# A change to a kernel

A Trainium2 kernel in raw Bass. Each change is traced through the code before it is run; then its result is given, and at the end why.

## The inputs

From the reference program:

~~~python
D_MODEL = 1024
BATCH = 1
SEQ = 512
DEPTH = 2
DEC_BATCH = 1
DEC_SEQ = 32
PAST_LEN = 1024
CHUNK = 64
Q_BLOCK = 128
N_MEM = 256
EPS = 1e-6
NEG_BIG = -1e30
EXP_CLIP = 80.0
FOX_HEADS = 8
FOX_DIM = 64
FOX_BIAS_INIT = 2.0
MLA_HEADS = 4
MLA_Q_RANK = 384
MLA_KV_RANK = 256
MLA_NOPE = 128
MLA_ROPE = 64
MLA_V = 128
ROPE_THETA = 10000.0
HG_HEADS = 4
HG_DK = 128
HG_DV = 128
X_HEADS = 4
X_DIM = 128
D_FF = 4 * D_MODEL
N_BRANCH = 3
BRANCH_W = 512
IN_SIZES = (FOX_HEADS * FOX_DIM, FOX_HEADS * FOX_DIM, FOX_HEADS * FOX_DIM, FOX_HEADS,
            MLA_Q_RANK, MLA_KV_RANK, MLA_ROPE,
            HG_HEADS * HG_DK, HG_HEADS * HG_DK, HG_HEADS * HG_DV, HG_HEADS * HG_DV,
            D_MODEL, D_MODEL, D_MODEL)
D_IN = sum(IN_SIZES)
kernel_name = 'hybrid_streaming_encoder_step'
~~~

The reference program's inputs, by name, type and shape:

~~~text
x_prompt: float32 [1, 512, 1024]
x_sample: float32 [1, 32, 1024]
cache_fox_k: float32 [2, 1, 1024, 8, 64]
cache_fox_v: float32 [2, 1, 1024, 8, 64]
cache_fox_logf: float32 [2, 1, 1024, 8]
cache_mla_ckv: float32 [2, 1, 1024, 256]
cache_mla_kpe: float32 [2, 1, 1024, 64]
state_hgrn: float32 [2, 1, 4, 128, 128]
cache_mem_k: float32 [2, 1, 256, 4, 128]
cache_mem_v: float32 [2, 1, 256, 4, 128]
mem_prompt: float32 [1, 256, 1024]
w_in: float32 [2, 1024, 7368]
b_fox: float32 [2, 8]
g_mla_q: float32 [2, 384]
w_mla_uq: float32 [2, 384, 768]
g_mla_kv: float32 [2, 256]
w_mla_ukv: float32 [2, 256, 1024]
g_hgrn_out: float32 [2, 128]
lb_hgrn: float32 [2, 512]
w_branch: float32 [2, 3, 512, 1024]
w_out: float32 [2, 1024, 1024]
w_xq: float32 [2, 1024, 512]
w_mem_k: float32 [2, 1024, 512]
w_mem_v: float32 [2, 1024, 512]
w_xo: float32 [2, 512, 1024]
w_up: float32 [2, 1024, 4096]
w_down: float32 [2, 4096, 1024]
g_norm: float32 [2, 6, 1024]
~~~

## The kernel

This version passes the check below. Parts that the changes do not touch are left out, as marked.

~~~python
from contextlib import ExitStack
import numpy as np
import concourse.bass as bass
from concourse import mybir
F32 = mybir.dt.float32
F32R = mybir.dt.float32r
U8 = mybir.dt.uint8
ALU = mybir.AluOpType
ACT = mybir.ActivationFunctionType
AX = mybir.AxisListType
P = 128
D_MODEL, SEQ, DEPTH, DEC_SEQ, PAST_LEN = 1024, 512, 2, 32, 1024
CHUNK, N_MEM, EPS, NEG_BIG, EXP_CLIP = 64, 256, 1e-6, -1e30, 80.0
FOX_HEADS, FOX_DIM = 8, 64
MLA_HEADS, MLA_Q_RANK, MLA_KV_RANK, MLA_NOPE, MLA_ROPE, MLA_V = 4, 384, 256, 128, 64, 128
# ... lines 16 to 19 left out
NT = SEQ + DEC_SEQ
HALF = NT // 2
TB = SEQ // P
KT = D_MODEL // P
MT = MLA_KV_RANK // P
# ... lines 25 to 27 left out
CACHED = PAST_LEN + DEC_SEQ
# ... lines 29 to 40 left out
K_HEAD = K_SEL + 256
K_END = K_HEAD + FOX_HEADS
V_NORM, V_CQ, V_CKV, V_HG, V_LB, V_ROWS = 0, 48, 51, 53, 54, 62
# ... lines 44 to 49 stand in the diff
    def __init__(self):
        self.fills, self.uses, self.of, self.layer = {}, {}, {}, None
    def add(self, bank, name, parts=1):
# ... lines 53 to 58 left out
GATES = {
    ("fox", -1): (0, 0), ("fox", 1): (0, 1), ("fox", 3): (0, 2), (("foxs", 0), "S"): (0, 3), (("foxs", 0), "PV"): (0, 4),
    (("foxs", 1), "S"): (0, 5), (("foxs", 1), "PV"): (0, 6), ("fox", "feat"): (0, 7),
    "kpe": (1, 0), "qpe": (1, 1), "rot": (1, 2), ("mla", -1): (1, 3), ("mla", 1): (1, 4), ("mlas", "S"): (1, 5),
    ("mlas", "PV"): (1, 6), ("mla", "feat"): (1, 7),
    "hi": (2, 0), "hi 2": (2, 1), "kd": (2, 6), "hg": (2, 7)}
# ... lines 65 to 80 left out
        kind = ("memk", "memv")[i // 4]
# ... lines 82 to 99 left out
SLOTS = weight_slots()
# ... lines 101 to 116 left out
def plan_layer(t, count, layer):
# ... lines 118 to 131 left out
        for tb in range(TB + 1):
            tr((kind, "tok", tb))
    def gate(at):
        if at in GATES:
# ... lines 136 to 149 left out
    def sample(kind, banks=("A0", "A1", "T"), batches=3):
# ... lines 151 to 172 left out
    for tb in range(TB + 1):
# ... lines 174 to 204 left out
    for tb in range(TB):
# ... lines 206 to 215 left out
        for lv in range(NL):
# ... lines 217 to 234 left out
    for kind in ("memk", "memv"):
# ... lines 236 to 265 left out
def hybrid_encoder(nc, A, O):
    with ExitStack() as ctx:
        def sb(name, shape, dt=F32):
# ... lines 269 to 285 left out
        masks = sb("level_masks", [P, NL, P], U8)
# ... lines 287 to 298 left out
        M = alternatives(
            4 * RW,
            [("U", [P, KT, NT], F32)],
            [("fk_s", [DEC_SEQ, 512], F32), ("fo_tok", [P, TB, 512], F32), ("ncums", [FOX_HEADS, CACHED], F32),
             ("ncum_parts", [P, SEQ], F32R)])
        m_area = sb("m_area", [P, RW])
        R = alternatives(
# ... lines 306 to 308 left out
            [("y_tok", [P, TB, D_MODEL], F32), ("ys_tok", [DEC_SEQ, D_MODEL], F32)],
            [("fvT", [P, 4, NT], F32)],
            [("fKc", [P, CB, 256], F32), ("fKT", [P, 2, PAST_LEN], F32), ("fVc", [P, CB, 256], F32),
# ... lines 312 to 321 stand in the diff
        )
        r_area = sb("r_area", [P, 2 * RW])
        S = alternatives(
            None,
            [("x_tok", [P, TB, D_MODEL], F32), ("xs_tok", [DEC_SEQ, D_MODEL], F32), ("mask32", [P, NL, P], F32)],
            [("fq", [P, FOX_HEADS, NT], F32), ("fk", [P, 4, NT], F32), ("fv_tok", [P, TB, 512], F32),
             ("fv_s", [DEC_SEQ, 512], F32), ("fk_tok", [P, TB, 512], F32),
             ("foS", [P, 4, DEC_SEQ], F32), ("fq_new", [P, FOX_HEADS, DEC_SEQ], F32),
             ("flogT", [FOX_HEADS, NT], F32), ("flogf", [P, TB + 1, FOX_HEADS], F32), ("clogf", [P, CB, FOX_HEADS], F32)],
            [("ckv", [P, MT, NT], F32), ("wukv", [P, MT, 1024], F32),
             ("qn", [P, 4, NT], F32), ("qpe", [P, 2, NT], F32), ("kn", [P, 4, SEQ], F32),
             ("vm", [P, TB, 512], F32), ("ckv_s", [DEC_SEQ, 512], F32), ("moS", [P, 4, DEC_SEQ], F32),
             ("mo_tok", [P, TB, 512], F32)],
            [("z0", [P, MT, NT], F32), ("z2", [P, MT, 1024], F32),
             ("z3", [P, 4, NT], F32), ("z4", [P, 2, NT], F32), ("msP", [P, CACHED], F32),
             ("msPT", [P, CB + 1, P], F32)],
            [("z5", [P, MT, NT], F32), ("z7", [P, MT, 1024], F32),
             ("z8", [P, 4, NT], F32), ("z9", [P, 2, NT], F32),
# ... lines 340 to 346 stand in the diff
             ("mk_tok", [P, MB, 512], F32), ("mv_tok", [P, MB, 512], F32),
             ("xoS", [P, 4, DEC_SEQ], F32), ("xsK", [P, MB, 512], F32), ("xsV", [P, MB, 512], F32),
             ("xsKT", [P, 4, N_MEM], F32)],
# ... lines 350 to 361 left out
        SCORES = psum[:, 4:7, :].rearrange("p a b -> p (a b)")
# ... lines 363 to 373 left out
        x_ready, cqn_ready, rope_ready = sem("x_ready"), sem("cqn_ready"), sem("rope_ready")
        row_max, sample_probs, o_hi_ready = sem("row_max"), sem("sample_probs"), sem("o_hi_ready")
# ... lines 376 to 379 left out
        zeros_ready = sem("zeros_ready")
# ... lines 381 to 387 left out
        NORMS = [KT, QT, MT, KT, KT, KT, KT, KT]
        SQ0 = [sum(NORMS[:k]) for k in range(len(NORMS))]
        PE_SUMS = (0, 4, 6)
        UNITS = [(0, slice(0, HALF)), (0, slice(HALF, NT))] + [(t, slice(0, NT)) for t in range(1, KT)]
# ... lines 392 to 397 left out
        layer_now = [None]
        VECS = 5 * 16
# ... lines 400 to 406 stand in the diff
            (zeros_ready, 4), (sigmoid_ready, 4 + 3 * KT), (r_hi_ready, 4 + MLP_GROUPS * KT),
            (r_lo_ready, 4 + MLP_GROUPS * KT), (DMA["vecs"], VECS), (DMA["columns"], 32), (DMA["state"], 16), (DMA["foxc"], 64),
# ... lines 409 to 411 left out
        def since(s, n):
            return n + layer_now[0] * next(per for of, per in PER_LAYER if of is s)
# ... lines 414 to 427 left out
        def bank_of(name):
            return BANK[turn(name)[0]]
        def one_bank(bank):
            return bank[:, 0, :] if len(bank.shape) == 3 else bank
        def fill_sem(name):
            return FILLED[turn(name)[0]]
        def empty_sem(name):
            return EMPTIED[turn(name)[0]]
        def gT(c0, c1, l=None):
            return gT_both[:, layer_now[0] if l is None else l, c0:c1]
# ... lines 438 to 447 left out
        def g_tile(name, rows=P):
# ... lines 449 to 453 left out
        SCALE = {"fox": 1.0, "mla": (MLA_NOPE + MLA_ROPE) ** -0.5, "x": X_DIM ** -0.5}
# ... lines 455 to 471 left out
        def load_slot(sp, l, s):
            matrix, row, kt, col, cols, _ = SLOTS[s]
# ... lines 474 to 528 left out
        def level_view(tile, lv):
            w = 2 * LEVELS[lv]
            return tile[:, 0:SEQ if w > DEC_SEQ else NT].rearrange("p (b w) -> p b w", w=w)
        def hg_difference(eng, i):
            h, lv = i // len(LEVELS), i % len(LEVELS)
            half = LEVELS[lv]
            e, w = level_view(S["hE"][:, i % 2, :], lv), level_view(S["hf"][:, h, :], lv)
            eng.tensor_tensor(e, w, w[:, :, half - 1:half].to_broadcast(list(e.shape)), ALU.subtract) \
                .then_inc(hl_diff, 1)
        def pool_hgrn(pool, l):
            emptied(pool, ("br", 1, KT - 1)), emptied(pool, ("br", 1, KT - 2))
            nc.gpsimd.memset(R["hAT"][:, :, :, :], 0.0).then_inc(zeros_ready, 1)
            nc.gpsimd.memset(R["hATs"][:, :, :], 0.0).then_inc(zeros_ready, 1)
            split_slot(pool, l, SLOT_OF["gate", 2, HG_GATE])
            pool.wait_ge(hz_vector, since(hz_vector, 1 + 3 * HG_HEADS))
            nc.gpsimd.memset(eg[:, :, :], 0.0).then_inc(zeros_ready, 1)
            nc.gpsimd.memset(acc_rs[:, :, :], 0.0).then_inc(zeros_ready, 1)
            for i in range(2, HG_HEADS * len(LEVELS)):
                pool.wait_ge(hl_scaled, since(hl_scaled, i - 1))
# ... lines 548 to 564 left out
        def gemm(pe, name, hi, lo, cols=(0, NT), wait_h=None, wait_r=None):
            G = bank_free(pe, name)
            whi, wlo = slot_weights(pe, name)
            kt = whi.shape[1]
            n = cols[1] - cols[0]
            parts = [(0, HALF), (HALF, NT)] if n == NT else [cols]
# ... lines 571 to 573 left out
            for k, a in order:
                c0, c1 = parts[a]
# ... lines 576 to 619 left out
        def half_product(pe, name, a, hi, lo):
# ... lines 621 to 623 left out
            for k in range(KT):
                pe.matmul(dst, whi[:, k, :], hi[:, k, c], start=k == 0, stop=False)
                pe.matmul(dst, whi[:, k, :], lo[:, k, c], start=False, stop=False)
                last = pe.matmul(dst, wlo[:, k, :], hi[:, k, c], start=False, stop=k == KT - 1)
            last.then_inc(fill_sem((name, a)), 1)
        def third_product(pe, name, hi, lo):
            for a in range(2):
                half_product(pe, name, a, hi, lo)
# ... lines 632 to 634 left out
        def stat(pe, k):
# ... lines 636 to 642 left out
            if not whole:
                pe.wait_ge(square_ready, since(square_ready, SQ0[k] + KT))
                for a in range(2):
                    pe.matmul(bank_of(("stat", k, a))[:, 0:HALF], ones, SQUARES[k][:, KT - 1, a * HALF:(a + 1) * HALF],
                              start=False, stop=True).then_inc(fill_sem(("stat", k, a)), 1)
        def transposes(pe, name, pieces):
            bank = one_bank(bank_free(pe, name))
            for tile, at in pieces:
                rows, cols = tile.shape[0], tile.shape[1]
                last = pe.transpose(bank[0:cols, at:at + rows], tile, ident[0:rows, 0:rows])
            last.then_inc(fill_sem(name), 1)
        def vector_transposes(pe, l):
            pe.wait_ge(DMA["vecs"], VECS * (l + 1))
# ... lines 656 to 662 stand in the diff
                    rows = tile.shape[0]
                    last = pe.transpose(bank[0:c1 - c0, at:at + rows], tile[:, c0:c1], ident[0:rows, 0:rows])
                    at += rows
                last.then_inc(fill_sem((kind, "tok", tb)), 1)
        def attention(pe, kind, scores, values, dv, prepare):
            units = prompt_units(HEADS[kind])
            for i in range(len(units) + 3):
                if i < len(units):
                    qb, h = units[i]
                    dst = bank_free(pe, (kind, "S", i))[:, 0:keys(kind, qb)]
                    scores(pe, qb, h, dst).then_inc(fill_sem((kind, "S", i)), 1)
# ... lines 674 to 678 left out
                if i >= 3:
                    u = i - 3
                    qb, h = units[u]
                    emptied(pe, (kind, "PT", u))
                    name = (kind, "O", qb)
                    dst = bank_free(pe, name) if h == 0 else bank_of(name)
                    nb = keys(kind, qb) // P
# ... lines 686 to 692 left out
        def sample_transposes(pe, kind, n_keys):
            Ps, _ = SBUF_P[kind]
            pe.wait_ge(sample_probs, since(sample_probs, SPROB[kind]))
            for j, b0 in enumerate(range(0, n_keys, 512)):
                blocks = [(Ps[:, b:min(b + P, n_keys)], b - b0) for b in range(b0, min(b0 + 512, n_keys), P)]
                bank = bank_free(pe, (kind, "PT", j))
                for tile, at in blocks:
                    cols = tile.shape[1]
# ... lines 701 to 733 left out
        def pe_fox(pe):
# ... lines 735 to 746 left out
            for tb in range(TB + 1):
                c0, c1 = (P * tb, P * tb + P) if tb < TB else (SEQ, NT)
# ... lines 749 to 777 left out
            for g in range(2):
# ... lines 779 to 781 left out
                for bank, c0, c1 in chunks(("A0", "A1", "T")):
# ... lines 783 to 785 left out
                    for f in range(2):
                        k = R["fKT"][:, f, c0:c1] if c0 < PAST_LEN else fk[:, 2 * g + f, SEQ:NT]
                        q = S["fq_new"][:, :, :].rearrange("p h n -> p (h n)")
                        q = q[:, 64 * (2 * g + f):64 * (2 * g + f) + 64]
                        last = pe.matmul(dst[64 * f:64 * f + 64, 0:c1 - c0], q, k,
                                         start=False, stop=True, skip_group_check=True)
                    last.then_inc(fill_sem((kind, "S", bank)), 1)
# ... lines 793 to 799 left out
                for f in range(2):
# ... lines 801 to 805 left out
                    last = pe.matmul(out, S["fv_s"][:, c:c + P], PTs[0:DEC_SEQ, CB, 64 * f:64 * f + 64],
# ... lines 807 to 813 left out
                name = ("rot", j, a)
                pe.matmul(bank_free(pe, name)[:, 0:HALF], cst[:, K_ROT:K_ROT + P], tile[:, a * HALF:(a + 1) * HALF],
                          start=True, stop=True).then_inc(fill_sem(name), 1)
# ... lines 817 to 822 stand in the diff
                gemm(pe, ("ckv", n), h_hi, h_lo)
                if n == 0:
                    stat(pe, 1)
            gemm(pe, ("kpe", 0), h_hi, h_lo)
            gate_product(pe, "kpe")
            stat(pe, 2)
            emptied(pe, ("kpe", 0))
            rot(pe, 0, kpe)
            pe.wait_ge(cqn_ready, since(cqn_ready, 1))
            pe.wait_ge(DMA["wuq"], since(DMA["wuq"], 32 * QT))
            for n in range(6):
                name = ("qn", n) if n < 4 else ("qpe", n - 4)
                G = bank_free(pe, name)
                for a in range(2):
                    for k in range(QT):
                        w = S["wuqn"][:, k, n, :] if n < 4 else \
                            S["wuqp"][:, k, 2 * (n - 4):2 * (n - 4) + 2, :].rearrange("p a b -> p (a b)")
                        last = pe.matmul(G[:, a, 0:HALF], w, cq[:, k, a * HALF:(a + 1) * HALF],
                                         start=k == 0, stop=k == QT - 1)
                last.then_inc(fill_sem(name), 1)
            gate_product(pe, "qpe")
            emptied(pe, ("qpe", 0))
            rot(pe, 1, qpe[:, 0, :])
# ... lines 846 to 852 stand in the diff
                G = bank_free(pe, ("kn", h))
                for c in range(MT):
                    last = pe.matmul(G[:, 0, :], wukv[:, c, 256 * h:256 * h + P], ckv[:, c, 0:SEQ],
                                     start=c == 0, stop=c == MT - 1)
                last.then_inc(fill_sem(("kn", h)), 1)
            for tb in range(TB):
                G = bank_free(pe, ("vm", tb))
                for c in range(MT):
                    wv = wukv[:, c, :].rearrange("p (h t d) -> p h t d", h=4, t=2)[:, :, 1, :]
                    last = pe.matmul(G[:, 0, :].rearrange("p (h d) -> p h d", h=4), ckv[:, c, P * tb:P * tb + P], wv,
                                     start=c == 0, stop=c == MT - 1)
                last.then_inc(fill_sem(("vm", tb)), 1)
# ... lines 865 to 873 stand in the diff
                if kind == "ckvT":
                    c, half = name[2] // 2, name[2] % 2
                    if name[2] == 0:
                        pe.wait_ge(DMA["mlac"], since(DMA["mlac"], 48))
                    transposes(pe, name, [(R["ckvc"][:, 4 * half + b, P * c:P * c + P], P * b) for b in range(4)])
                elif kind == "kpeT":
# ... lines 880 to 882 left out
                else:
                    emptied(pe, ("mlas", "wukT", 0)), emptied(pe, ("mlas", "wukT", 1))
                    dst = one_bank(bank_free(pe, name))
                    for c in range(MT):
                        for h in range(4):
                            last = pe.matmul(dst[:, P * c + 32 * h:P * c + 32 * h + 32],
                                             R["wukT"][:, h, P * c:P * c + P], qn[:, h, SEQ:NT], start=True, stop=True)
# ... lines 890 to 892 left out
            for bank, c0, c1 in chunks(("A0", "A1", "T")):
                dst = bank_free(pe, ("mlas", "S", bank))
                old = c0 < PAST_LEN
                for c in range(MT):
                    k = R["ckvT"][:, c, c0:c1] if old else ckv[:, c, SEQ:NT]
# ... lines 898 to 904 stand in the diff
            gate_product(pe, ("mlas", "S"))
            sample_transposes(pe, "mlas", CACHED)
            dst = bank_free(pe, ("mlas", "PV"))
            for c in range(MT):
# ... lines 909 to 911 left out
                last = pe.matmul(dst[:, P * c:P * c + P], S["ckv_s"][:, P * c:P * c + P],
                                 S["msPT"][0:DEC_SEQ, CB, :], start=False, stop=True)
# ... lines 914 to 917 left out
            for h in range(4):
                for c in range(MT):
                    last = pe.matmul(dst[:, 32 * h:32 * h + 32], wukv[:, c, 256 * h + P:256 * h + 2 * P],
                                     R["lat"][:, c, 32 * h:32 * h + 32], start=c == 0, stop=c == MT - 1)
# ... lines 922 to 924 left out
        def pe_hgrn(pe):
            hq, lc, hk = S["hq"], S["hf"], S["hk"]
            for kind in ("hf", "hg", "hq", "hi"):
                for n in range(4):
                    gemm(pe, (kind, n), h_hi, h_lo)
            gate_product(pe, "hi"), gate_product(pe, "hi 2")
            emptied(pe, ("hi", 3)), emptied(pe, ("hi", 2))
            tokens(pe, "hi", [R["hviT"][:, n, :] for n in range(4)])
            emptied(pe, ("hi", "tok", TB)), emptied(pe, ("hi", "tok", TB - 1))
            def products(h, lv):
                name = ("hgA", h, lv)
                G = bank_free(pe, name)
# ... lines 937 to 942 left out
                    q, k = hq[:, h, :], hk[:, h, :]
                for tb in range(TB):
# ... lines 945 to 951 stand in the diff
                dst = bank_free(pe, ("hg", "U", h))
                for tb in range(TB):
                    last = pe.matmul(dst[:, P * tb:P * tb + P], R["hkdT"][:, tb, :], S["hv"][:, tb, P * h:P * h + P],
# ... lines 955 to 961 stand in the diff
                emptied(pe, ("hg", "U", h))
                dst = bank_free(pe, ("hg", "O", h))
                for tb in range(TB):
                    out = dst[:, P * tb:P * tb + P]
                    last = pe.matmul(out, R["hAT"][:, h % 2, tb, :], S["hv"][:, tb, P * h:P * h + P],
# ... lines 967 to 969 left out
                                         start=False, stop=True)
                last.then_inc(fill_sem(("hg", "O", h)), 1)
# ... lines 972 to 978 stand in the diff
            for h in range(HG_HEADS + 1):
                for lv in range(NL):
# ... lines 981 to 987 left out
                        half_product(pe, ("gate", 2, HG_GATE + h), HG_GATE_AT.index(lv), h_hi, h_lo)
                if h < HG_HEADS:
# ... lines 990 to 996 stand in the diff
            for f in range(4):
                emptied(pe, ("hg", "O", f)), emptied(pe, ("hg", "Os", f))
                name = ("hg", "feat", f)
                G = bank_free(pe, name)
                for tb in range(TB):
                    pe.transpose(G[:, 0, P * tb:P * tb + P], R["ho_tok"][:, tb, P * f:P * f + P], ident)
                pe.transpose(G[:, 1, 0:DEC_SEQ], S["ho_s"][:, P * f:P * f + P], ident[0:DEC_SEQ, 0:DEC_SEQ]) \
                    .then_inc(fill_sem(name), 1)
            branch(pe, 2)
        def pe_layer(pe):
# ... lines 1007 to 1023 left out
            def scores(pe, qb, h, dst):
                return pe.matmul(dst, xq[:, h, P * qb:P * qb + P], S["mkT"][:, h, :], start=True, stop=True)
# ... lines 1026 to 1061 left out
        def act_code():
            n = [0]
            def chain(ins):
                ins.then_inc(scalar_chain, 1)
# ... lines 1066 to 1068 left out
            copy = nc.scalar.copy
# ... lines 1070 to 1084 left out
            def h_high(act):
                for t in range(KT):
                    act.wait_ge(h32_ready, since(h32_ready, t + 1))
                    copy(h_hi[:, t, :], U[:, t, :]).then_inc(h_hi_ready, 1)
# ... lines 1089 to 1097 left out
            def evacuate(act, name, out):
                filled(act, name)
                copy(out, g_tile(name, out.shape[0])).then_inc(empty_sem(name), 1)
            def square_and_keep(act, name, sq_tile, keep):
                filled(act, name)
                nc.scalar.activation(both(sq_tile), g_tile(name), ACT.Square).then_inc(square_ready, 1)
                copy(both(keep), g_tile(name)).then_inc(empty_sem(name), 1)
            def keep_prepared(act, name):
# ... lines 1106 to 1119 left out
                copy(out, bank).then_inc(empty_sem(name), 1)
            def attention(act, kind):
                units = prompt_units(HEADS[kind])
                for i in range(len(units) + 3):
                    if 2 <= i <= len(units) + 1:
# ... lines 1125 to 1127 left out
                        if u >= 2:
                            qb, h = units[u - 2]
# ... lines 1130 to 1132 left out
                    if i < len(units):
                        nk = keys(kind, units[i][0])
                        act.wait_ge(row_max, since(row_max, RMAX[kind] + i + 1))
                        exp(eg[:, i % 2, 0:nk], bank_of((kind, "S", i))[:, 0:nk], bias=negmax[:, i:i + 1],
                            scale=SCALE[kind], accum_out=rsum[:, i:i + 1]).then_inc(empty_sem((kind, "S", i)), 1)
# ... lines 1138 to 1143 left out
            def sample(act, kind, n_keys, o_out, prepared=()):
                Ps, PTs = SBUF_P[kind]
                act.wait_ge(row_max, since(row_max, RMAX[kind] + 1))
                for j, c0 in enumerate(range(0, n_keys, 512)):
                    c1 = min(c0 + 512, n_keys)
# ... lines 1149 to 1155 left out
                for j, c0 in enumerate(range(0, n_keys, 512)):
# ... lines 1157 to 1162 left out
                    else:
                        copy(PTs[0:DEC_SEQ, 4 * j, :], bank_of(name)[0:DEC_SEQ, 0:P]).then_inc(empty_sem(name), 1)
                name = (kind, "PV")
                filled(act, name)
                if kind[0] == "foxs":
                    pv = bank_of(name)[:, 0:P].rearrange("p (f j n) -> p f j n", f=2, j=2)
                    chain(copy(o_out[0:64], pv[0:64, :, 0, :]))
                    copy(o_out[64:P], pv[64:P, :, 1, :]).then_inc(empty_sem(name), 1)
# ... lines 1171 to 1174 left out
            def o_high(act, kind):
                copy(r_hi[:, 0:4, SEQ:NT], O_S[kind][:, :, :]).then_inc(o_hi_ready, 1)
                for f in range(4):
                    name = (kind, "feat", f)
                    filled(act, name)
                    copy(r_hi[:, f, 0:SEQ], bank_of(name)).then_inc(o_hi_ready, 1)
            def memory_high(act, j):
                name = ("memT", j)
                filled(act, name)
                copy(S["m_hi"][:, 2 * j:2 * j + 2, :], bank_of(name).rearrange("p (f n) -> p f n", f=2)) \
                    .then_inc(o_hi_ready, 1)
# ... lines 1186 to 1192 left out
            def memory_keep(act, at):
                for i in MEMORY_AT.get(at, ()):
# ... lines 1195 to 1197 left out
                    copy(tile[:, name[1], :], bank_of(name)[:, 0, 0:N_MEM]).then_inc(empty_sem(name), 1)
# ... lines 1199 to 1201 left out
            def store(act, name, l, prompt, sample, key="out"):
                if prompt is not None:
# ... lines 1204 to 1206 left out
                    act.dma_start(dst.rearrange("(b p) c -> p b c", p=P), prompt).then_inc(DMA[key], 16)
                if sample is not None:
# ... lines 1209 to 1211 left out
                    act.dma_start(dst, sample).then_inc(DMA[key], 16)
# ... lines 1213 to 1260 left out
            def act_mla(act, l):
# ... lines 1262 to 1280 left out
                for kind, tile in (("kn", S["kn"]), ("vm", S["vm"])):
                    for m in range(4):
                        filled(act, (kind, m))
                        copy(tile[:, m, :], bank_of((kind, m))[:, 0, :]).then_inc(empty_sem((kind, m)), 1)
# ... lines 1285 to 1299 left out
            def act_hgrn(act, l):
# ... lines 1301 to 1305 left out
                def other(kind, m):
                    if kind == "hq":
                        evacuate(act, ("hq", m), both(S["hq"][:, m, :]))
                    elif kind == "hi":
                        if m == 0:
                            emptied(act, ("br", 1, KT - 1)), emptied(act, ("br", 1, KT - 2))
                        evacuate(act, ("hi", m), both(R["hviT"][:, m, :]))
                    else:
                        sigmoid(act, ("hg", m), S["hg"][:, m, :])
                others = [(kind, m) for kind in ("hg", "hq", "hi") for m in range(4)]
# ... lines 1316 to 1331 left out
                def keep_kd(h):
                    name = ("hg", "kdT", h)
                    filled(act, name)
                    copy(R["hkdT"][:, :, :], bank_of(name).rearrange("p (b c) -> p b c", b=TB)) \
# ... lines 1336 to 1342 stand in the diff
                        [(bank_of(new)[0:DEC_SEQ, 0:P], DEC_SEQ)]
                def output_squares(h):
                    filled(act, ("hg", "O", h)), filled(act, ("hg", "Os", h))
                    for tb, (o, rows) in enumerate(output_blocks(h)):
                        chain(nc.scalar.activation(R["hsq"][0:rows, :], o, ACT.Square,
                                                   accum_out=small[0:rows, tb:tb + 1]))
                        wait_chain(act)
                def output_scales(h):
                    for func, kw in ((ACT.Ln, lambda r: dict(bias=eps[0:r, 0:1], scale=1.0 / HG_DIM)),
                                     (ACT.Exp, lambda r: dict(scale=-0.5))):
                        wait_chain(act)
                        for rows, c0, c1 in ((P, 0, TB), (DEC_SEQ, TB, TB + 1)):
                            rms = small[0:rows, c0:c1]
                            chain(nc.scalar.activation(rms, rms, func, **kw(rows)))
                def keep_outputs(h):
                    wait_chain(act)
                    for tb, (o, rows) in enumerate(output_blocks(h)):
                        out = R["ho_tok"][:, tb, P * h:P * h + P] if tb < TB else S["ho_s"][:, P * h:P * h + P]
                        ins = nc.scalar.activation(out, o, ACT.Copy, scale=small[0:rows, tb:tb + 1])
                        if tb < TB - 1:
                            chain(ins)
                        else:
                            ins.then_inc(empty_sem(("hg", "O" if tb < TB else "Os", h)), 1)
                for h in range(HG_HEADS):
                    for lv, half in enumerate(LEVELS):
                        i = h * len(LEVELS) + lv
                        n_tok = SEQ if 2 * half > DEC_SEQ else NT
# ... lines 1370 to 1400 left out
                for f in range(4):
                    emptied(act, ("hg", "feat", f))
                    copy(r_hi[:, f, :], hE[:, f % 2, :]).then_inc(r_hi_ready, 1)
# ... lines 1404 to 1408 left out
            def act_cross(act, l):
                for m in range(KT):
                    emptied(act, ("br", 2, m))
                    copy(h_hi[:, m, :], U[:, m, :]).then_inc(h_hi_ready, 1)
# ... lines 1413 to 1463 left out
        def dve_code():
            n = [3]
            V = nc.vector
            def step(v, ins):
                n[0] += 1
                ins.then_inc(vector_chain, 1)
                v.wait_ge(vector_chain, n[0])
            def square_add(v, k, tiles, t):
                v.wait_ge(square_ready, since(square_ready, SQ0[k] + t + 1))
                first = tiles[:, 0, :] if t == 1 else acc
                ins = V.tensor_tensor(acc, first, tiles[:, t, :], ALU.add)
                if t < NORMS[k] - 1 - (k in POSTS):
                    step(v, ins)
                else:
                    ins.then_inc(square_sum_ready, 1)
# ... lines 1479 to 1485 left out
            def x_low(v, u, base, gcol, hi, lo, l):
                t, c = UNITS[u]
                v.wait_ge(h_hi_ready, since(h_hi_ready, base + u + 1))
                V.scalar_tensor_tensor(lo[:, t, c], x[:, t, c], gT(gcol + t, gcol + t + 1, l), hi[:, t, c].bitcast(F32),
# ... lines 1490 to 1504 left out
                        x_low(v, i - 2, *then)
            def to_tokens(v, kind, prompt, sample, cols):
# ... lines 1507 to 1514 stand in the diff
                def outputs(qb):
                    if kind == "mla" and qb == 0:
                        v.wait_ge(DMA["ckv_out"], since(DMA["ckv_out"], 64))
                    name = (kind, "O", qb)
                    filled(v, name)
                    inv = rinv[:, qb * heads:(qb + 1) * heads]
                    step(v, V.reciprocal(inv, rsum[:, qb * heads:(qb + 1) * heads]))
                    V.tensor_tensor(O_TOK[kind][:, qb, :].rearrange("p (h d) -> p h d", h=heads),
                                    bank_of(name).rearrange("p (h d) -> p h d", h=heads),
                                    inv.unsqueeze(2).to_broadcast([P, heads, dv]), ALU.mult) \
                        .then_inc(empty_sem(name), 1)
                for i, (qb, h) in enumerate(units):
                    name = (kind, "S", i)
                    filled(v, name)
                    bank, nk = bank_of(name), keys(kind, qb)
# ... lines 1530 to 1532 left out
                    ins = V.tensor_reduce(negmax[:, i:i + 1], bank[:, 0:nk], AX.X, ALU.max, negate=True)
                    if SCALE[kind] != 1.0:
                        step(v, ins)
                        ins = V.tensor_scalar_mul(negmax[:, i:i + 1], negmax[:, i:i + 1], SCALE[kind])
                    ins.then_inc(row_max, 1)
                    gate(v, (kind, i))
                    if h == 2 and qb:
                        outputs(qb - 1)
                outputs(TB - 1)
            def sample(v, kind, n_keys, masked):
# ... lines 1543 to 1548 left out
                ins = V.tensor_reduce(negmax[:, 63:64], SCORES[:, 0:n_keys], AX.X, ALU.max, negate=True)
                if SCALE[kind] != 1.0:
                    step(v, ins)
                    ins = V.tensor_scalar_mul(negmax[:, 63:64], negmax[:, 63:64], SCALE[kind])
                ins.then_inc(row_max, 1)
# ... lines 1554 to 1558 left out
                V.tensor_scalar_mul(Ps[:, 0:n_keys], Ps[:, 0:n_keys], rinv[:, 63:64]).then_inc(sample_probs, 1)
            def o_low(v, kind):
                v.wait_ge(o_hi_ready, since(o_hi_ready, OHI[kind] + 1))
                step(v, V.tensor_tensor(r_lo[:, 0:4, SEQ:NT], O_S[kind][:, :, :], r_hi[:, 0:4, SEQ:NT].bitcast(F32),
                                        ALU.subtract))
                for f in range(4):
                    name = (kind, "feat", f)
                    v.wait_ge(o_hi_ready, since(o_hi_ready, OHI[kind] + f + 2))
                    V.tensor_tensor(r_lo[:, f, 0:SEQ], bank_of(name), r_hi[:, f, 0:SEQ].bitcast(F32), ALU.subtract) \
                        .then_inc(empty_sem(name), 1)
            def memory_low(v, j):
                name = ("memT", j)
                v.wait_ge(o_hi_ready, since(o_hi_ready, 11 + j))
# ... lines 1572 to 1598 left out
            def vectors(v, l):
                name = ("vec",)
                filled(v, name)
                V.tensor_copy(gT_both[:, l, 0:V_ROWS], bank_of(name)[:, 0:V_ROWS]).then_inc(empty_sem(name), 1)
                emptied(v, name)
            def queries(v, m):
                for part, _, _ in pieces(("fq", m)):
                    filled(v, part)
                for part, src, c in pieces(("fq", m)):
                    for j in range(2):
                        r = slice(64 * j, 64 * j + 64)
                        ins = V.scalar_tensor_tensor(like(S["fq"][r, 2 * m + j, c], src), src[r], FOX_DIM ** -0.5,
                                                     like(rs[r, c], src), ALU.mult, ALU.mult)
                        if j:
                            ins.then_inc(empty_sem(part), 1)
# ... lines 1614 to 1645 left out
            def dve_fox(v):
# ... lines 1647 to 1658 left out
                for tb in range(TB + 1):
                    rows = P if tb < TB else DEC_SEQ
# ... lines 1661 to 1669 left out
                step(v, V.tensor_copy(high, e1[:, 0:SEQ]))
                step(v, V.tensor_tensor(parts[LOW_ROWS:LOW_ROWS + FOX_HEADS, :], e1[:, 0:SEQ], high.bitcast(F32),
                                        ALU.subtract))
                to_tokens(v, "fv", S["fv_tok"], S["fv_s"], 512)
                for j in range(2):
# ... lines 1675 to 1677 left out
                    V.tensor_tensor_scan(ncums[:, 512 * j:512 * j + 512], e0[:, 0:512], bank_of(name)[0:FOX_HEADS, :],
                                         init, ALU.mult, ALU.subtract).then_inc(empty_sem(name), 1)
                    emptied(v, name)
                V.tensor_tensor_scan(ncums[:, PAST_LEN:CACHED], e0[:, 0:DEC_SEQ], flog[:, SEQ:NT],
# ... lines 1682 to 1685 left out
                for g in range(2):
                    sample(v, ("foxs", g), CACHED, True)
# ... lines 1688 to 1691 left out
            def rope(v, j, tile):
                t = eg[:, 0, :]
                for a in range(2):
                    name = ("rot", j, a)
                    c = slice(a * HALF, (a + 1) * HALF)
                    filled(v, name)
                    V.tensor_tensor(t[:, c], bank_of(name)[:, 0:HALF], SIN[:, c], ALU.mult).then_inc(empty_sem(name), 1)
# ... lines 1699 to 1705 stand in the diff
                    square_sum(v, k, S["msq"])
                    if k == 2:
                        gate(v, "kpe")
                    v.wait_ge(rs_ready, since(rs_ready, RS_AT[k]))
                    for t in range(nt):
                        ins = V.scalar_tensor_tensor(tile[:, t, :], tile[:, t, :], gT(col + t, col + t + 1), rs,
                                                     ALU.mult, ALU.mult)
                        if k == 1 and t == nt - 1:
                            ins.then_inc(cqn_ready, 1)
# ... lines 1715 to 1720 stand in the diff
                gate(v, "rot")
                to_tokens(v, "ckv", S["mo_tok"], S["ckv_s"], 320)
                gate(v, ("mla", -1))
                attention(v, "mla", cst[:, K_CHUNK:K_CHUNK + P], MLA_V)
                sample(v, "mlas", CACHED, False)
# ... lines 1726 to 1729 left out
            def dve_hgrn(v):
# ... lines 1731 to 1756 left out
                AT, ATs = R["hAT"], R["hATs"]
# ... lines 1758 to 1769 left out
                def choose(h, lv):
# ... lines 1771 to 1773 left out
                        emptied(v, ("hgA", h, lv - 1))
                    G = bank_of(name)
# ... lines 1776 to 1783 stand in the diff
                    clamp(v, ("gate", 2, m), GT[:, m, :])
                def decay_differences(h):
                    kd, lc = R["hkd"], hf[:, h, :]
                    if h:
                        filled(v, ("hg", "kdT", h - 1)), filled(v, ("hg", "kdTs", h - 1))
                    ends = lc[:, 0:SEQ].rearrange("p (b w) -> p b w", w=P)
                    V.tensor_tensor(kd[:, 0:SEQ].rearrange("p (b w) -> p b w", w=P), ends,
                                    ends[:, :, P - 1:P].to_broadcast([P, TB, P]), ALU.subtract)
                    V.tensor_scalar(kd[:, SEQ:NT], lc[:, SEQ:NT], lc[:, NT - 1:NT], None, ALU.subtract) \
# ... lines 1793 to 1797 left out
                def states(h):
                    name = ("hg", "U", h)
                    filled(v, name)
                    bank, ST = bank_of(name), R["hST"]
# ... lines 1802 to 1808 left out
                def new_state(h):
# ... lines 1810 to 1812 left out
                    V.scalar_tensor_tensor(R["hS0"][:, h, :], R["hS0"][:, h, :], small[:, 16 + TB:17 + TB],
                                           bank_of(name)[:, 0:P], ALU.mult, ALU.add).then_inc(empty_sem(name), 1)
# ... lines 1815 to 1817 left out
                v.wait_ge(zeros_ready, since(zeros_ready, 4))
# ... lines 1819 to 1859 left out
            def dve_cross(v):
                low(v, KT - 1, MERGED, U)
                square_sum(v, 3, sq)
                for kind, tile in (("memk", S["mk_tok"]), ("memv", S["mv_tok"])):
                    for b in range(MB):
                        name = (kind, "tok", b)
                        filled(v, name)
                        V.tensor_copy(tile[:, b, :], bank_of(name)).then_inc(empty_sem(name), 1)
# ... lines 1868 to 1960 left out
        def _(pe):
            layer_now[0] = "in"
            pe.wait_ge(ident_loaded, 16)
            for j, (tb, c) in enumerate(x_pieces()):
# ... lines 1965 to 1967 left out
                rows = tok.shape[0]
# ... lines 1969 to 1977 left out
            for c in range(2):
# ... lines 1979 to 1981 left out
                for tb in range(TB + 1):
                    c0, c1 = block_tokens(tb)
# ... lines 1984 to 1989 left out
        def _(act):
# ... lines 1991 to 2003 left out
            for c in range(2):
                for tb in range(TB + 1):
# ... lines 2006 to 2008 left out
                    nc.scalar.copy(dst, bank_of(name)[0:dst.shape[0], :]).then_inc(empty_sem(name), 1)
        @block.vector
        def _(v):
# ... lines 2012 to 2014 left out
            for j, (tb, c) in enumerate(x_pieces()):
                filled(v, ("x", j))
                c0, c1 = block_tokens(tb)
# ... lines 2018 to 2026 left out
            nc.vector.tensor_copy(masks[:, :, :], S["mask32"][:, :, :]).then_inc(vector_chain, 1)
# ... lines 2028 to 2045 left out
def shape_constants():
# ... lines 2047 to 2071 left out
    masks = np.zeros((P, NL, P), np.float32)
# ... lines 2073 to 2092 left out
    for name, shape in _OUTS.items():
# ... lines 2094 to 2097 left out
~~~

## The check

Each version is built for the chip and then run in the instruction-level simulator with its race detector on. The run must end, and the outputs must be finite and agree with the reference within bounds. A version can fail by a data race, a semaphore race, a deadlock, NaN or inf, wrong values, a read of memory that it has not written, or a refusal by the build. The simulator fills memory that was never written with NaN and refuses most reads of bytes that still belong to an earlier tile.

## Change 1, to the kernel above

~~~diff
--- before.py
+++ after.py
@@ -44,6 +44,7 @@
 LEVELS = [64, 32, 16, 8, 4, 2, 1]
 NL = len(LEVELS) + 1
 LOW_ROWS = 32
+NEW_ROWS = slice(P - DEC_SEQ, P)
 BIG, SMALL = 2.0 ** 60, 2.0 ** -60
 assert PAST_LEN % CHUNK == 0 and DEC_SEQ <= CHUNK
 class Turns:
@@ -312,10 +313,11 @@
              ("fPs", [P, CACHED], F32), ("fPTs", [P, CB + 1, P], F32)],
             [("ckvc", [P, CB, 256], F32), ("ckvT", [P, MT, PAST_LEN], F32), ("kpec", [P, CB, 128], F32),
              ("kpeT", [P, PAST_LEN], F32), ("wukT", [P, 4, 256], F32), ("qabs", [P, MT, P], F32),
-             ("lat", [P, MT, P], F32), ("kpe", [P, NT], F32)],
+             ("kpe", [P, NT], F32), ("lat", [P, MT, P], F32)],
+            [("rgap", [P, 7968], F32), ("kpe_odd", [P, NT], F32)],
             [("hgap0", [P, 2176], F32), ("ho_tok", [P, TB, 512], F32), ("hsq", [P, HG_DIM], F32),
              ("hST", [P, TB, P], F32), ("hAT", [P, 2, TB, P], F32),
-             ("hATs", [DEC_SEQ, 2, DEC_SEQ], F32), ("hkdT", [P, TB, P], F32), ("hkdTs", [DEC_SEQ, P], F32),
+             ("hATs", [P, 2, DEC_SEQ], F32), ("hkdT", [P, TB, P], F32), ("hkdTs", [P, P], F32),
              ("hS0", [P, HG_HEADS, P], F32), ("hSf", [P, HG_HEADS, P], F32),
              ("hkd", [P, NT], F32), ("hqd", [P, NT], F32)],
             [("hviT", [P, 4, NT], F32)],
@@ -340,7 +342,7 @@
              ("wuqn", [P, QT, 4, P], F32), ("wuqp", [P, QT, 4, 64], F32), ("cq", [P, QT, NT], F32),
              ("msq", [P, QT, NT], F32)],
             [("hq", [P, 4, NT], F32), ("hf", [P, 4, NT], F32), ("hk", [P, 4, NT], F32), ("hg", [P, 4, NT], F32),
-             ("hv", [P, TB, 512], F32), ("hv_s", [DEC_SEQ, 512], F32), ("ho_s", [DEC_SEQ, 512], F32),
+             ("hv", [P, TB, 512], F32), ("hv_s", [P, 512], F32), ("ho_s", [DEC_SEQ, 512], F32),
              ("hE", [P, 2, NT], F32)],
             [("xq", [P, 4, NT], F32), ("xo_tok", [P, TB, 512], F32),
              ("mkT", [P, 4, N_MEM], F32), ("mvT", [P, 4, N_MEM], F32),
@@ -400,7 +402,7 @@
         PER_LAYER = [
             (square_ready, sum(NORMS)), (square_sum_ready, len(NORMS) - len(PE_SUMS)), (rs_ready, RS_AT[-1]),
             (h32_ready, KT), (h_hi_ready, H_PARTS), (h_lo_ready, H_PARTS), (x_ready, 3 * NU),
-            (cqn_ready, 1), (rope_ready, 3), (row_max, 68), (sample_probs, 4), (o_hi_ready, 19),
+            (cqn_ready, 1), (rope_ready, 5), (row_max, 68), (sample_probs, 4), (o_hi_ready, 19),
             (ff_vector, 2), (ff_scalar, 1), (ncum_ready, 1), (hz_vector, 1 + 3 * HG_HEADS),
             (hz_scalar, 1 + 2 * HG_HEADS), (hl_diff, HG_HEADS * len(LEVELS)), (hl_exp, HG_HEADS * len(LEVELS)),
             (hl_scaled, HG_HEADS * len(LEVELS)), (hd_diff, HG_HEADS), (hd_exp, HG_HEADS), (hd_scaled, HG_HEADS),
@@ -656,7 +658,7 @@
             transposes(pe, ("vec",), [(vecs[0:V_ROWS, :], 0)])
         def tokens(pe, kind, tiles):
             for tb in range(TB + 1):
-                c0, c1 = (P * tb, P * tb + P) if tb < TB else (SEQ, NT)
+                c0, c1 = (P * tb, P * tb + P) if tb < TB else (NT - P if kind == "hi" else SEQ, NT)
                 bank = bank_free(pe, (kind, "tok", tb))
                 at = 0
                 for tile in tiles:
@@ -817,6 +819,7 @@
         def pe_mla(pe):
             ckv, kpe, wukv, qn, qpe = S["ckv"], R["kpe"], S["wukv"], S["qn"], S["qpe"]
             cq, kn, vm = S["cq"], S["kn"], S["vm"]
+            KPE = (kpe, R["kpe_odd"])
             for n in range(QT):
                 gemm(pe, ("cq", n), h_hi, h_lo)
             for n in range(MT):
@@ -846,7 +849,7 @@
             emptied(pe, ("qpe", 1))
             rot(pe, 2, qpe[:, 1, :])
             gate_product(pe, "rot")
-            pe.wait_ge(rope_ready, since(rope_ready, 3))
+            pe.wait_ge(rope_ready, since(rope_ready, 5))
             tokens(pe, "ckv", [ckv[:, 0, :], ckv[:, 1, :], kpe[0:MLA_ROPE, :]])
             pe.wait_ge(DMA["wukv"], since(DMA["wukv"], 16))
             for h in range(4):
@@ -865,9 +868,9 @@
             gate_product(pe, ("mla", -1))
             emptied(pe, ("kn", 3)), emptied(pe, ("vm", 3)), emptied(pe, ("vm", 2))
             def scores(pe, qb, h, dst):
-                r, n = 64 * (h % 2), dst.shape[1]
+                n = dst.shape[1]
                 pe.matmul(dst, qn[:, h, P * qb:P * qb + P], kn[:, h, 0:n], start=True, stop=False)
-                return pe.matmul(dst, qpe[r:r + 64, h // 2, P * qb:P * qb + P], kpe[r:r + 64, 0:n],
+                return pe.matmul(dst, qpe[:, h // 2, P * qb:P * qb + P], KPE[h % 2][:, 0:n],
                                  start=False, stop=True)
             def latent(name):
                 kind = name[1]
@@ -898,7 +901,7 @@
                     pe.matmul(dst[:, 0:c1 - c0], R["qabs"][:, c, :], k, start=c == 0, stop=c == MT - 1)
                 for j in range(4):
                     r = 64 * (j % 2)
-                    k = R["kpeT"][r:r + 64, c0:c1] if old else kpe[r:r + 64, SEQ:NT]
+                    k = R["kpeT"][r:r + 64, c0:c1] if old else KPE[j % 2][r:r + 64, SEQ:NT]
                     last = pe.matmul(dst[32 * j:32 * j + 32, 0:c1 - c0], qpe[r:r + 64, j // 2, SEQ:NT], k,
                                      start=False, stop=True, skip_group_check=True)
                 last.then_inc(fill_sem(("mlas", "S", bank)), 1)
@@ -945,7 +948,7 @@
                     last = pe.matmul(G[:, 0, P * tb:P * tb + P], k[:, P * tb:P * tb + P], q[:, P * tb:P * tb + P],
                                      start=True, stop=True)
                 if diagonal or LEVELS[lv] < DEC_SEQ:
-                    last = pe.matmul(G[0:DEC_SEQ, 1, 0:DEC_SEQ], k[:, SEQ:NT], q[:, SEQ:NT], start=True, stop=True)
+                    last = pe.matmul(G[:, 1, 0:DEC_SEQ], k[:, NT - P:NT], q[:, SEQ:NT], start=True, stop=True)
                 last.then_inc(fill_sem(name), 1)
             def state_updates(h):
                 emptied(pe, ("hg", "kdTs", h)), emptied(pe, ("hg", "kdT", h))
@@ -955,7 +958,7 @@
                                      start=True, stop=True)
                 last.then_inc(fill_sem(("hg", "U", h)), 1)
                 dst = bank_free(pe, ("hg", "Us", h))
-                pe.matmul(dst[:, 0:P], R["hkdTs"][:, :], S["hv_s"][:, P * h:P * h + P], start=True, stop=True) \
+                pe.matmul(dst[:, 0:P], R["hkdTs"][NEW_ROWS, :], S["hv_s"][NEW_ROWS, P * h:P * h + P], start=True, stop=True) \
                     .then_inc(fill_sem(("hg", "Us", h)), 1)
             def outputs(h):
                 emptied(pe, ("hgA", h, NL - 1))
@@ -972,7 +975,7 @@
                 if h == 0:
                     pe.wait_ge(DMA["state"], since(DMA["state"], 16))
                 dst = bank_free(pe, ("hg", "Os", h))
-                pe.matmul(dst[0:DEC_SEQ, 0:P], R["hATs"][:, h % 2, :], S["hv_s"][:, P * h:P * h + P],
+                pe.matmul(dst[0:DEC_SEQ, 0:P], R["hATs"][NEW_ROWS, h % 2, :], S["hv_s"][NEW_ROWS, P * h:P * h + P],
                           start=True, stop=False)
                 pe.matmul(dst[0:DEC_SEQ, 0:P], R["hqd"][:, SEQ:NT], R["hS0"][:, h, :], start=False, stop=True) \
                     .then_inc(fill_sem(("hg", "Os", h)), 1)
@@ -990,7 +993,7 @@
                     pe.wait_ge(hd_scaled, since(hd_scaled, h + 1))
                     kd = R["hkd"]
                     transposes(pe, ("hg", "kdT", h), [(kd[:, P * tb:P * tb + P], P * tb) for tb in range(TB)])
-                    transposes(pe, ("hg", "kdTs", h), [(kd[:, SEQ:NT], 0)])
+                    transposes(pe, ("hg", "kdTs", h), [(kd[:, NT - P:NT], 0)])
                 if h == HG_HEADS - 1:
                     gate_product(pe, "kd")
             gate_product(pe, "hg")
@@ -1336,7 +1339,7 @@
                         .then_inc(empty_sem(name), 1)
                     name = ("hg", "kdTs", h)
                     filled(act, name)
-                    copy(R["hkdTs"][:, :], bank_of(name)[0:DEC_SEQ, 0:P]).then_inc(empty_sem(name), 1)
+                    copy(R["hkdTs"][NEW_ROWS, :], bank_of(name)[NEW_ROWS, 0:P]).then_inc(empty_sem(name), 1)
                 def output_blocks(h):
                     prompt, new = ("hg", "O", h), ("hg", "Os", h)
                     return [(bank_of(prompt)[:, P * tb:P * tb + P], P) for tb in range(TB)] + \
@@ -1507,8 +1510,9 @@
                 for tb in range(TB + 1):
                     name = (kind, "tok", tb)
                     filled(v, name)
-                    dst = prompt[:, tb, 0:cols] if tb < TB else sample[:, 0:cols]
-                    V.tensor_copy(dst, bank_of(name)[0:dst.shape[0], 0:cols]).then_inc(empty_sem(name), 1)
+                    rows = slice(0, P) if tb < TB else NEW_ROWS if kind == "hi" else slice(0, DEC_SEQ)
+                    dst = prompt[:, tb, 0:cols] if tb < TB else sample[rows, 0:cols]
+                    V.tensor_copy(dst, bank_of(name)[rows, 0:cols]).then_inc(empty_sem(name), 1)
             def attention(v, kind, mask, dv):
                 heads = HEADS[kind]
                 units = prompt_units(heads)
@@ -1699,7 +1703,7 @@
                     emptied(v, name)
                 step(v, V.tensor_tensor(tile, tile, COS, ALU.mult))
                 V.tensor_tensor(tile, tile, t, ALU.add).then_inc(rope_ready, 1)
-                v.wait_ge(rope_ready, since(rope_ready, j + 1))
+                v.wait_ge(rope_ready, since(rope_ready, j + 1 if j == 0 else j + 3))
             def dve_mla(v):
                 cq, ckv = S["cq"], S["ckv"]
                 for k, nt, tile, col in ((1, QT, cq, V_CQ), (2, MT, ckv, V_CKV)):
@@ -1715,6 +1719,10 @@
                         else:
                             step(v, ins)
                 rope(v, 0, R["kpe"][:, :])
+                V.memset(R["kpe_odd"][0:64, :], 0.0)
+                V.tensor_copy(R["kpe_odd"][64:P, :], R["kpe"][64:P, :]).then_inc(rope_ready, 1)
+                v.wait_ge(rope_ready, since(rope_ready, 2))
+                V.memset(R["kpe"][64:P, :], 0.0).then_inc(rope_ready, 1)
                 gate(v, "qpe")
                 rope(v, 1, S["qpe"][:, 0, :])
                 rope(v, 2, S["qpe"][:, 1, :])
@@ -1776,8 +1784,8 @@
                     mask = masks[:, lv, :].unsqueeze(1).to_broadcast([P, TB, P])
                     ins = V.copy_predicated(AT[:, h % 2, :, :], mask, G[:, 0, :].rearrange("p (b t) -> p b t", b=TB))
                     if lv == NL - 1 or LEVELS[lv] < DEC_SEQ:
-                        ins = V.copy_predicated(ATs[:, h % 2, :], masks[0:DEC_SEQ, lv, 0:DEC_SEQ],
-                                                G[0:DEC_SEQ, 1, 0:DEC_SEQ])
+                        ins = V.copy_predicated(ATs[NEW_ROWS, h % 2, :], masks[NEW_ROWS, lv, NEW_ROWS],
+                                                G[NEW_ROWS, 1, 0:DEC_SEQ])
                     ins.then_inc(empty_sem(name), 1)
                 def between(h):
                     m = HG_GATE + h
~~~

### Trace

1. Hunks in order.
- `NEW_ROWS` is partitions 96..127.
- R: `kpe` and `lat` swap places, and a new alternative adds `kpe_odd` behind a gap of 7968. `hATs` and `hkdTs` grow to 128 partitions.
- S: `hv_s` grows to 128 partitions.
- `rope_ready` goes from 3 to 5 per layer.
- `tokens`: for "hi" the last block is columns 416..543.
- `pe_mla`: `KPE` is defined, PE waits for 5, prompt scores contract 128 rows, and odd sample scores read `kpe_odd`.
- `pe_hgrn`: the new-token products write `G[:, 1, 0:32]`. `Us` and `Os` contract rows 96..127. `kdTs` transposes 128 columns.
- ACT copies `hkdTs` at rows 96..127. `to_tokens` picks rows.
- DVE: `rope` waits are renumbered, `dve_mla` adds two memsets and a copy, and `choose` uses rows 96..127.

2. R layout in floats per partition. NT = 544. CB is left out; PAST_LEN / 128 = 8 fits its uses. `ckvc` 0..2048, `ckvT` to 4096, `kpec` to 5120, `kpeT` to 6144, `wukT` to 7168, `qabs` to 7424, `kpe` 7424..7968, `lat` 7968..8224. `kpe_odd` is 7968..8512. RW is also left out; KT·NT = 4352 gives 8704. The HGRN row sums to 2176 + 2048 + 128 + 512 + 1024 + 64 + 512 + 128 + 512 + 512 + 544 + 544 = 8704, unchanged because only partition counts moved (with HG_DIM 128). `kpe_odd` ends below that, so no space is lost.

3. `lat` and `kpe_odd` share 7968..8224. Is `lat` written while `kpe_odd` is still needed? The readers of `kpe_odd` are the prompt `scores` and the odd j of the sample scores. `lat` feeds the matmul after `("mlas", "PV")`; in the printed `sample`, ACT does `filled(act, name)` for PV before the output copy. PV is issued on PE after all score matmuls, and the Trainium skill says matmuls start and complete in program order. The exact line that names `lat` as the target is left out, but its contents come from PV. Nothing reads `kpe_odd` after that in the layer. In the next layer it is rewritten before use, long after `lat` was read.

4. What lay there before? `fPTs` follows 2048·3 + 1056 = 7200 and runs to 8352, so it overlaps both `kpe` and `kpe_odd`. Its readers are the fox PV matmuls. DVE writes `kpe_odd` after `rope(v, 0, ...)`, which did `filled(v, name)` on ("rot", 0, a). PE produced those after the fox work and the cq, ckv and kpe products. `kpe` itself is evacuated after its own gemm, also later on PE. Later, `hkd` (7616..8160) and `hqd` (8160..8704) overwrite these bytes, but only after HGRN products that follow the MLA branch on PE. Lines 306 to 308 name unseen tiles and decide nothing here.

5. Semaphore arithmetic, layer 0. `rope(v, 0)` increments to 1 and waits for `j + 1` = 1. `V.memset(R["kpe_odd"][0:64, :], 0.0)` carries no increment; the copy of rows 64..127 takes the count to 2; DVE waits for 2; the memset of `kpe[64:P]` makes 3. `rope(v, 1)` makes 4 and waits j + 3 = 4. `rope(v, 2)` makes 5 and waits 5. PE waits for 5. Layer 1 adds 5 by `PER_LAYER`, giving 6, 7, 8, 9, 10. All printed increments come from DVE, in order. The plain memset precedes the incremented copy in DVE's strict FIFO, and the copy's completion is what the later waits rest on. No other printed waiter used 3.

6. Hazards on `kpe`. The copy reads rows 64..127 after the wait for 1, so RAW is closed. The zeroing memset follows `v.wait_ge(rope_ready, since(rope_ready, 2))`, so WAR is closed. Could PE's `rot(pe, 0, kpe)`, which reads all 128 rows, still be reading? `rope` waited for both rot fills first. `tokens` reads `kpe[0:MLA_ROPE, :]` only, which stays intact, and after 5.

7. Values of the prompt scores. h = 0: `qpe[:, 0]` against `kpe`, whose rows 64..127 are zero, leaves head 0's 64 rows. h = 1: `kpe_odd` has zero rows 0..63, leaving rows 64..127. h = 3 uses `qpe[:, 1]` and `kpe_odd`. All `qpe` rows are written, since each of its two gemm groups takes 2·64 = 128 columns. Sample scores: j = 1, 3 read `KPE[1][64:128, SEQ:NT]`, which is copied over all NT columns; j = 0, 2 read `kpe[0:64]`. The old rows 64..127 of `kpe` have no printed reader left apart from the zero product.

8. "hi" tokens, tb = 4: `hviT[:, n, 416:544]` has 128 columns, so `bank[0:128, at:at+128]` is written for at = 0, 128, 256, 384. Token 512 + i lands on row 96 + i. DVE copies `bank[96:128, 0:512]` into `hv_s[96:128]`. Other kinds keep SEQ..NT and rows 0..31. The matching readers take `hv_s[NEW_ROWS]`.

9. `kdTs`: `kd[:, 416:544]` transposes to rows 0..127, with new tokens at 96..127. ACT copies those to `hkdTs[96:128]`. `Us` contracts `hkdTs[96:128]` (M = 128) with `hv_s[96:128]`. Both operands start at 96 with 32 rows. Rows 0..95 of both tiles are never written; does any printed line read them? None does.

10. Products: `k[:, 416:544]` as stationary gives 128 output rows in `G[:, 1, 0:32]`. Row 96 + s is new key s. The extra columns 416..511 were already read by the prompt block tb = 3. `choose` takes `G[96:128, 1, 0:32]` with `masks[96:128, lv, 96:128]`. For halves 16 to 1 the blocks are at most 32 wide, and 96 is a multiple of 32, so this corner should equal the 0..31 corner; the diagonal does as well. The mask builder is left out, but prompt use already needs this periodic pattern. `hATs` is fully zeroed by Pool, now on 128 partitions. The wider memset covers columns 5888..5952, inside `kpeT`, and waits for `("br", 1, KT - 1)`, after the MLA readers.

11. Legality. Is row position 96 allowed for a K = 32 matmul? The Trainium skill's TensorE page allows operand starts at 0, 32, 64 and 96. Builder limits beyond that are not printed. `Os` first uses rows 96..127, then K = 128 accumulates into the same bank. The PSUM page warns of different row tiles of one tiling mode sharing a bank; here the second matmul spans all rows, including that tile's, so it is not a disjoint row tile. `copy_predicated` has mask and output in quadrant 3 and one PSUM input. ACT and DVE copies keep 96 on both sides, 32 rows.

12. Weighing. The riskiest new access is `kpe_odd`, sharing bytes with `lat`. It is closed by `filled(act, name)` on PV together with PE order. The next risk is the row-96 matmul operand under an unseen builder check. No printed line yields a wrong value, a missed wait or an unwritten read, so a pass is the forecast.

Verdict before the run: it passes the check (chance of passing: 80 in 100).

### Result

The version passed the check. It also gave the right result on a Trainium2 chip.

## Why change 1 passed

A near version failed with a data race:

~~~text
RaceCondition: Serialization hazard (Pool instruction with Q7 core 6 writing SBUF partitions 96-111 then Pool instruction with Q7 core 0 writing SBUF partitions 96-111): the earlier instruction is Pool instruction #128 and engine Pool is only synchronized with Pool instructions through #126 when the current instruction issues; two Q7 cores both reading, or both writing, the same 16 SBUF partitions at the same time can corrupt data and hang the Pool engine (seen on trn2 hardware). Make the Pool engine wait for the earlier instruction's completion before it issues the current one.
Earlier instruction:
[cut]
~~~

From that version to this one:

~~~diff
--- before.py
+++ after.py
@@ -541,5 +541,5 @@
             emptied(pool, ("br", 1, KT - 1)), emptied(pool, ("br", 1, KT - 2))
             nc.gpsimd.memset(R["hAT"][:, :, :, :], 0.0).then_inc(zeros_ready, 1)
-            nc.gpsimd.memset(R["hATs"][NEW_ROWS, :, :], 0.0).then_inc(zeros_ready, 1)
+            nc.gpsimd.memset(R["hATs"][:, :, :], 0.0).then_inc(zeros_ready, 1)
             split_slot(pool, l, SLOT_OF["gate", 2, HG_GATE])
             pool.wait_ge(hz_vector, since(hz_vector, 1 + 3 * HG_HEADS))
~~~

The easiest place to break is the clearing of `hATs`. Readers use only `hATs[NEW_ROWS]`, partitions 96..127, so clearing just those rows looks natural. The passing kernel keeps `nc.gpsimd.memset(R["hATs"][:, :, :], 0.0)`. Because the declaration now says `[P, 2, DEC_SEQ]`, it covers 128 partitions from partition 0.

The deciding rule: a Pool instruction's Q7 cores are counted from its operand's start partition, and no printed wait stands between this memset and the `hAT` memset directly before it. From start 0, core 6 serves 96..111 in both. The near version's `hATs[NEW_ROWS]` starts at 96, so core 0 served 96..111 while core 6 could still be writing `hAT` there. The message says exactly that: core 6, then core 0, on partitions 96-111, with Pool synchronized only through #126 when #128 was the earlier instruction. The printed part does not name the lines; likely #128 is the `hAT` memset.

The bytes differ (`hAT` 4864..5888, `hATs` 5888..5952 in floats), so byte overlap is not the issue. The rule comes from the message. The GPSIMD page supports it: consecutive Pool instructions are no barrier between cores. The rest holds: `rope_ready` is 5 on every side, and `kpe_odd` ends before `lat` is written.

The trace in hindsight. The forecast was right, but its reasons missed the riskiest place. Step 10 noted that the `hATs` memset grew to 128 partitions, asked only about bytes and the branch wait, and never compared the Q7 cores of the two neighbouring Pool memsets. Step 12 ranked `kpe_odd` first instead.



Recounted: the HGRN row is 8704, `kpe_odd` 7968..8512, `fPTs` 7200..8352, and `rope_ready` 5 then 10. Step 2 rested on an unseen RW, step 3 on the unseen line writing `lat`, step 10 on the unseen mask builder and step 11 on unseen builder checks. The pass settles that the build accepts the row-96 matmuls, that the masks fit, and that the new layout raised no reported race.

To carry over. When a tile's used rows move to a different start partition, check each Pool instruction on it against its Pool neighbours: unsynchronized operands with different start partitions can put two Q7 cores on the same 16 partitions, even where the bytes differ.
